# A change to a kernel

A Trainium2 kernel in Tile. Each change is traced through the code before it is run; then its result is given, and at the end why.

## The inputs

From the reference program:

~~~python
D_MODEL = 1024
BATCH = 1
SEQ = 2048
DEPTH = 1
N_META = 16
SSM_WIDTH = D_MODEL // 2
SSM_GROUP = 16
SSM_GROUPS = SSM_WIDTH // SSM_GROUP
SSM_STATE = 64
MLSTM_WIDTH = D_MODEL // 2
MLSTM_HEADS = 4
MLSTM_HEAD_DIM = MLSTM_WIDTH // MLSTM_HEADS
MLSTM_CHUNK = 64
QK_CONV = 4
FFN_DIM = 2816
FFN_CONV = 3
NORM_EPS = 1e-6
PAD_LOG_INPUT_GATE = -1e4
IN_WIDTHS = (SSM_WIDTH, MLSTM_WIDTH, MLSTM_WIDTH, MLSTM_WIDTH, MLSTM_WIDTH, MLSTM_HEADS, MLSTM_HEADS, D_MODEL, D_MODEL)
IN_SPLITS = tuple(int(s) for s in np.cumsum(IN_WIDTHS)[:-1])
N_IN = int(sum(IN_WIDTHS))
kernel_name = 'hybrid_s5_mlstm_gated_trunk'
~~~

The reference program's inputs, by name, type and shape:

~~~text
x: float32 [1, 2048, 1024]
meta_tokens: float32 [16, 1024]
g_mix_pre: float32 [1, 1024]
g_mix_post: float32 [1, 1024]
w_in: float32 [1, 1024, 4616]
b_gates: float32 [1, 8]
ssm_lambda_re: float32 [1, 32, 64]
ssm_lambda_im: float32 [1, 32, 64]
ssm_b_re: float32 [1, 32, 64, 16]
ssm_b_im: float32 [1, 32, 64, 16]
ssm_c_re: float32 [1, 32, 16, 64]
ssm_c_im: float32 [1, 32, 16, 64]
ssm_d: float32 [1, 32, 16]
ssm_log_dt: float32 [1, 32]
w_ssm_glu: float32 [1, 512, 512]
w_qk_conv: float32 [1, 4, 1024]
b_qk_conv: float32 [1, 1024]
g_head_norm: float32 [1, 512]
w_branch_ssm: float32 [1, 512, 1024]
w_branch_mlstm: float32 [1, 512, 1024]
w_out: float32 [1, 1024, 1024]
g_ffn_pre: float32 [1, 1024]
g_ffn_post: float32 [1, 1024]
w_ffn_gate: float32 [1, 1024, 2816]
w_ffn_up: float32 [1, 1024, 2816]
w_ffn_conv: float32 [1, 3, 2816]
b_ffn_conv: float32 [1, 2816]
w_ffn_down: float32 [1, 2816, 1024]
~~~

## The kernel

This version passes the check below. Parts that the changes do not touch are left out, as marked.

~~~python
import math
from contextlib import ExitStack
import concourse.bass as bass
import concourse.tile as tile
from concourse import mybir
from concourse._compat import with_exitstack
from concourse.masks import make_identity
F32 = mybir.dt.float32
F32R = mybir.dt.float32r
I32 = mybir.dt.int32
AF = mybir.ActivationFunctionType
ALU = mybir.AluOpType
PSUM = bass.MemoryType.PSUM
DRAM = bass.MemoryType.DRAM
L = 2064
NM = 16
D = 1024
KD = 8
FF = 2816
NF = 22
EPS = 1e-6
MAGIC = 12582912.0
NEG = -1e30
C8 = 258
PS_BUFS = {"mm": 2, "ac": 4, "tp": 2}
OB = 10
QK_GAIN = 4.0 * math.sqrt(128.0)
class Small:
    def __init__(self, pl, prefix, bufs):
        self.pl, self.prefix, self.bufs = pl, prefix, bufs
    def tile(self, shape, dt, tag, name):
        return self.pl.tile(shape, dt, tag=self.prefix + tag, name=name, bufs=self.bufs)
def tok_tiles():
    yield 0, 0, NM
    for i in range(16):
        yield i + 1, NM + 128 * i, 128
# ... lines 37 to 46 left out
):
    nc = tc.nc
    S, V, G, P, T = nc.scalar, nc.vector, nc.gpsimd, nc.sync, nc.tensor
    def pool(stack, name, bufs=1, side=None, space=None):
        kw = {}
        if side:
            kw["side"] = side
        if space is not None:
            kw["space"] = space
        return stack.enter_context(tc.tile_pool(name=name, bufs=bufs, reuse_waits="tile", **kw))
    dp = pool(ctx, "scratch", space=DRAM)
    u_d = dp.tile([32, 8, 16, C8], F32, name="u_d")
    rs_d = dp.tile([17, 128], F32, name="rs_d")
    v_d = dp.tile([L, 512], F32, name="v_d")
    qk_d = dp.tile([8, 128, L], F32, name="qk_d")
    o_d = dp.tile([4, 128, L], F32, name="o_d")
    gab_d = dp.tile([16, 128, L], F32, name="gab_d")
    yb_d = dp.tile([L, 512], F32, name="yb_d")
    ys_d = dp.tile([32, 16, 8, C8], F32, name="ys_d")
    nmx_d = dp.tile([68, 128], F32, name="nmx_d")
    h1_d = dp.tile([L, D], F32, name="h1_d")
    h2_d = dp.tile([128, KD, L], F32, name="h2_d")
    o3_d = dp.tile([512, D], F32, name="o3_d")
    t13_d = dp.tile([128, 4, 1024], F32, name="t13_d")
    t42_d = dp.tile([128, 4, 1024], F32, name="t42_d")
    y_d = dp.tile([NF, 128, 2048], F32, name="y_d")
    s_d = dp.tile([8, 4, 128, 11, 128], F32, name="s_d")
    wt_d = dp.tile([2, 4, 128, 11, 256], F32, name="wt_d")
    yo_d = dp.tile([16, 128, 512], F32, name="yo_d")
    win_d = dp.tile([8, 128, 512], F32, name="win_d")
    tt_d = dp.tile([8, 128, 512], F32, name="tt_d")
    wo1_d = dp.tile([8, 128, 512], F32, name="wo1_d")
    e_d = dp.tile([8, 128, 4 * 66], F32, name="e_d")
    const = pool(ctx, "const")
    ident = const.tile([128, 128], F32, name="ident")
    make_identity(nc, ident)
    neghalf = const.tile([128, 8], F32, name="neghalf")
    V.memset(neghalf, -0.5)
    S.activation(neghalf[:, 1:2], neghalf[:, 0:1], AF.Copy)
    def bcast_row(dst, src_row):
        P.dma_start(out=dst, in_=src_row.partition_broadcast(dst.shape[0]))
    def rstd_of(pl, ssq, rows, n, scale):
        ms = pl.tile([128, n], F32, tag="ms", name="ms")
        V.tensor_scalar(ms[:rows], ssq[:rows], scale, EPS, ALU.mult, ALU.add)
        rs = pl.tile([128, n], F32, tag="rs", name="rs")
        G.tensor_tensor(rs[:rows], ms[:rows], neghalf[:rows, :n], ALU.pow)
        return rs
    g3 = const.tile([128, KD], F32, name="g3")
    halo = const.tile([128, NF, 2], F32, name="halo")
    cwf = const.tile([128, NF, 3], F32, name="cwf")
    cbf = const.tile([128, NF], F32, name="cbf")
    def ffn_constants():
        P.dma_start(out=g3, in_=g_ffn_pre)
        P.dma_start(out=cwf, in_=conv_f)
        P.dma_start(out=cbf, in_=b_f)
    def norm_rows(t, pl, t0, rows, post=None):
# ... lines 103 to 105 left out
        else:
            P.dma_start(out=xt, in_=x[t0 - NM:t0 - NM + 128, :])
            P.dma_start(out=hs, in_=o3_d[t0 - NM - 1536:t0 - NM - 1408, :])
            sq = pl.tile([128, 1], F32, tag="sqo", name="sqo")
# ... lines 110 to 114 left out
        ssq = pl.tile([128, 1], F32, tag="ssq", name="ssq")
# ... lines 116 to 118 left out
    def norm_cols(t, t0, rows):
        xt, hs = t[:, 0:D], t[:, D:2 * D]
        hr = xt.rearrange("p (k t) -> p k t", k=KD)
        per = 4 if rows > 64 else 8
        for q in range(8 // per):
            tp = pst("tp", [128, per, rows])
            for j in range(per):
                k = q * per + j
                T.transpose(tp[:, j, :], hs[:rows, k * 128:(k + 1) * 128], ident[:rows, :rows])
            ks = slice(q * per, q * per + per)
            V.tensor_tensor(hr[:, ks, :rows], tp, g3[:, ks].unsqueeze(2).to_broadcast([128, per, rows]), ALU.mult)
        P.dma_start(out=h2_d[:, :, t0:t0 + rows], in_=hr[:, :, :rows])
    def split_w(pl, ws, n, scale=1.0):
        wh = pl.tile([128, n], F32R, tag="wh", name="wh")
        wl = pl.tile([128, n], F32R, tag="wl", name="wl")
        S.activation(wh, ws, AF.Copy, scale=scale)
        if scale == 1.0:
            V.tensor_tensor(wl, ws, wh.bitcast(F32), ALU.subtract)
        else:
            V.scalar_tensor_tensor(wl, ws, scale, wh.bitcast(F32), ALU.mult, ALU.subtract)
        return wh, wl
    def load_w(pl, src, n, scale=1.0):
        ws = pl.tile([128, n], F32, tag="ws", name="ws")
        P.dma_start(out=ws, in_=src)
        wh, wl = split_w(pl, ws, n, scale)
        kt = n // 128
        r = "p (k f) -> p k f"
        return wh.rearrange(r, k=kt), wl.rearrange(r, k=kt)
    def mm3(ps, lh, ll, rh, rl, first, last):
        T.matmul(out=ps, lhsT=lh, rhs=rh, start=first, stop=False)
        T.matmul(out=ps, lhsT=lh, rhs=rl, start=False, stop=False)
        T.matmul(out=ps, lhsT=ll, rhs=rh, start=False, stop=last)
    def mm3x(ps, lh, ll, rh, rl, first, last):
        T.matmul(out=ps, lhsT=lh, rhs=rh, start=first, stop=False, skip_group_check=True)
        T.matmul(out=ps, lhsT=lh, rhs=rl, start=False, stop=False, skip_group_check=True)
        T.matmul(out=ps, lhsT=ll, rhs=rh, start=False, stop=last, skip_group_check=True)
    TN = [(0, 414), (414, 414), (828, 412), (1240, 412), (1652, 412)]
# ... lines 156 to 158 left out
    def pst(tag, shape):
        return psp.tile(shape, F32, tag=tag, name=tag, bufs=PS_BUFS[tag])
# ... lines 161 to 164 left out
    hTh = hp.tile([128, KD, L], F32R, name="hTh")
    hTl = hp.tile([128, KD, L], F32R, name="hTl")
    G_t = gp.tile([128, 17, 8], F32, name="G_t")
    V.memset(G_t, 0.0)
    RS = gp.tile([128, 17], F32, name="RS")
    V.memset(RS, 1.0)
    rb = gp.tile([128, L], F32, name="rb")
    tiles = list(tok_tiles())
    with ExitStack() as phV:
# ... lines 174 to 176 left out
        g1 = ap_.tile([128, KD], F32, name="g1", bufs=1)
        P.dma_start(out=g1, in_=g_mix_pre)
        vh1 = [dw.tile([128, D], F32R, tag="wh", name="vh1") for _ in range(2)]
        vl1 = [dw.tile([128, D], F32R, tag="wl", name="vl1") for _ in range(2)]
        vh0 = uw.tile([128, KD, 264], F32R, name="vh0")
        vl0 = uw.tile([128, KD, 264], F32R, name="vl0")
        wg = uw.tile([128, KD, 8], F32, name="wg")
        def split(hi, lo, w):
            S.activation(hi, w, AF.Copy)
            V.tensor_tensor(lo, w, hi.bitcast(F32), ALU.subtract)
        def v_weights(k):
            pl_, tag = (dw, "ws") if k < 4 else (ap_, "xt")
            ws = pl_.tile([128, D], F32, tag=tag, name="uws").rearrange("p (k n) -> p k n", k=2)
            P.dma_start(out=ws, in_=w_v[k * 128:(k + 2) * 128, :].rearrange("(k p) n -> p k n", k=2))
            split(vh0[:, k:k + 2, 8:264], vl0[:, k:k + 2, 8:264], ws[:, :, 0:256])
            v1 = lambda t: t[k // 4].rearrange("p (k n) -> p k n", k=4)[:, k % 4:k % 4 + 2]
            split(v1(vh1), v1(vl1), ws[:, :, 256:512])
        def h_piece(c0, n, k0, nk):
            xs = ap_.tile([128, 576], F32, tag="xs", name="xs", bufs=3)[:, :nk * n].rearrange("p (k c) -> p k c", k=nk)
            P.dma_start(out=xs, in_=h0_t[k0 * 128:(k0 + nk) * 128, c0:c0 + n].rearrange("(k p) c -> p k c", k=nk))
            for i in range(nk):
                k = k0 + i
                dh, dl = hTh[:, k, c0:c0 + n], hTl[:, k, c0:c0 + n]
                S.activation(dh, xs[:, i], AF.Copy, scale=g1[:, k:k + 1])
                V.scalar_tensor_tensor(dl, xs[:, i], g1[:, k:k + 1], dh.bitcast(F32), ALU.mult, ALU.subtract)
        def token_scale(i, t0, rows):
            xt = ap_.tile([128, D], F32, tag="xt", name="xt")
            P.dma_start(out=xt[:rows], in_=meta[0:NM, :] if i == 0 else x[t0 - NM:t0 - NM + 128, :])
            ssq = ap_.tile([128, 1], F32, tag="ssq", name="ssq")
            S.activation(xt[:rows], xt[:rows], AF.Square, accum_out=ssq[:rows])
            ms = ap_.tile([128, 1], F32, tag="ms", name="ms")
            V.tensor_scalar(ms[:rows], ssq[:rows], 1.0 / D, EPS, ALU.mult, ALU.add)
            G.tensor_tensor(RS[:rows, i:i + 1], ms[:rows], neghalf[:rows, 0:1], ALU.pow)
        def v_tile(i, t0, rows):
            R = slice(0, rows)
# ... lines 212 to 217 left out
            ev = uw.tile([128, 520], F32, tag="uev", name="uev", bufs=2)
# ... lines 219 to 225 left out
        P.dma_start(out=wg, in_=w_g.rearrange("(k p) n -> p k n", k=KD))
# ... lines 227 to 245 left out
        rsr = uw.tile([17, 128], F32, name="rsr", bufs=1)
        V.tensor_copy(rsr, tpr)
        P.dma_start(out=rs_d, in_=rsr)
        bcast_row(rb[:, 0:NM], rs_d[0:1, 0:NM])
        P.dma_start(out=rb[:, NM:L], in_=rs_d[1:17, :].rearrange("a t -> (a t)").partition_broadcast(128))
    def v_round(pl, dst, src):
        V.tensor_scalar(dst, src, MAGIC, None, ALU.add)
        V.tensor_scalar(dst, dst, MAGIC, None, ALU.subtract)
    def v_exp(pl, xin, n, pre):
        def t(nm, dt=F32):
            return pl.tile([128, n], dt, tag=pre + nm, name=pre + nm)
# ... lines 257 to 271 left out
        for src in (n1, nn):
# ... lines 273 to 277 left out
    def v_sincos(pl, th, n, pre):
        def t(nm):
            return pl.tile([128, n], F32, tag=pre + nm, name=pre + nm)
# ... lines 281 to 304 left out
    def dense_tiles(m, pieces=TN, tags=("mm",)):
        wh, wl = load_w(dw, w_m[m], D)
        for i, (n0, n) in enumerate(pieces):
            ps = pst(tags[i % len(tags)], [128, n])
            for k in range(KD):
                mm3(ps, wh[:, k], wl[:, k], hTh[:, k, n0:n0 + n], hTl[:, k, n0:n0 + n], k == 0, k == KD - 1)
            yield n0, n, ps
    TG = [(NM - 2 + 410 * i, 410) for i in range(5)]
    def dense_gate(m, pl, dst):
        for n0, n, ps in dense_tiles(m, TG):
            ev = pl.tile([128, 414], F32, tag="ev", name="ev")
            V.tensor_tensor(ev[:, :n], ps, rb[:, n0:n0 + n], ALU.mult)
            S.activation(ev[:, :n], ev[:, :n], AF.Tanh, scale=0.5)
            P.dma_start(out=dst[:, n0:n0 + n], in_=ev[:, :n])
    def dense_u(m, pl):
        for n0, n, ps in dense_tiles(28 + m, [(344 * i, 344) for i in range(6)], ("ac", "mm")):
            if n0 % 1032 == 0:
                ut = pl.tile([128, 8, 129], F32, tag="ut", name="ut")
            c0 = (n0 % 1032) // 8
            V.tensor_tensor(ut[:, :, c0:c0 + 43], ps.rearrange("p (c j) -> p j c", j=8),
                            rb[:, n0:n0 + n].rearrange("p (c j) -> p j c", j=8), ALU.mult)
            if n0 % 1032 == 688:
                h0 = n0 // 1032 * 129
                for g in range(8):
                    P.dma_start(out=u_d[m * 8 + g, :, :, h0:h0 + 129].rearrange("j h c -> h j c"),
                                in_=ut[g * 16:(g + 1) * 16])
    def ssm(pl):
        def load_blk(blk):
            wi = pl.tile([128, 4, 128], F32, tag="wi", name="wi")
            tt = pl.tile([128, 4, 128], F32, tag="tt", name="tt")
            w1 = pl.tile([128, 4, 128], F32, tag="w1", name="w1")
            et = pl.tile([128, 4, 66], F32, tag="et", name="et", bufs=2)
            for dst, src in ((wi, win_d), (tt, tt_d), (w1, wo1_d)):
                P.dma_start(out=dst.rearrange("p g c -> p (g c)"), in_=src[blk])
            P.dma_start(out=et.rearrange("p g a -> p (g a)"), in_=e_d[blk])
            ug = pl.tile([128, 4, C8], F32, tag="ug", name="ug", bufs=2)
            P.dma_start(out=ug, in_=u_d[blk * 4:blk * 4 + 4].rearrange("g j h c -> (j h) g c"))
            return wi, tt, w1, et, ug
        nxt = load_blk(0)
        for blk in range(8):
            wi, tt, w1, et, ug = nxt
            for g in range(4):
                cc = pl.tile([128, 17, 16], F32, tag="cc", name="cc", bufs=2)
                ss = pl.tile([128, 17, 16], F32, tag="ss", name="ss", bufs=2)
                tb = pl.tile([128, 17, 16], F32, tag="tb", name="tb")
# ... lines 350 to 362 left out
                vs = pl.tile([128, C8], F32, tag="vs", name="vs")
                S.activation(vs[0:64], vp[64:128], AF.Copy)
                S.activation(vs[64:128], vp[0:64], AF.Copy)
                a1 = pl.tile([128, C8], F32, tag="a1", name="a1", bufs=2)
# ... lines 367 to 369 left out
                xr = pl.tile([128, C8], F32, tag="xr", name="xr")
                V.tensor_tensor_scan(xr, R8[:, blk * 4 + g:blk * 4 + g + 1].to_broadcast([128, C8]), a1, 0.0,
                                     ALU.mult, ALU.add)
                xc = pl.tile([128, C8], F32, tag="xc", name="xc", bufs=2)
                xs = pl.tile([128, C8], F32, tag="xs", name="xs", bufs=2)
# ... lines 375 to 383 left out
                yo = pl.tile([128, C8], F32, tag="yo", name="yo", bufs=3)
# ... lines 385 to 388 left out
    def dense_qk(m, pl, wt, bt):
        prev = None
        for n0, n, ps in dense_tiles(m):
            buf = pl.tile([128, 3 + 414], F32, tag="buf", name="buf", bufs=3)
# ... lines 393 to 398 left out
            c = pl.tile([128, 414], F32, tag="c", name="c", bufs=2)
# ... lines 400 to 402 left out
            t = pl.tile([128, 414], F32, tag="t", name="t", bufs=2)
# ... lines 404 to 406 left out
    def mlstm(pl):
        ghb = pl.tile([128, 512], F32, tag="ghb", name="ghb", bufs=1)
# ... lines 409 to 411 left out
        for c, t0, rows in tok_tiles():
            qt = pl.tile([128, 4, 128], F32, tag="qt", name="qt")
            kt = pl.tile([128, 4, 128], F32, tag="kt", name="kt")
            vt = pl.tile([128, 4, 129], F32, tag="vt", name="vt")
            nm = pl.tile([128, 4, 128], F32, tag="nm", name="nm")
            R = slice(0, rows)
# ... lines 418 to 427 left out
            arg = pl.tile([128, 4, 128], F32, tag="arg", name="arg")
# ... lines 429 to 435 left out
            kw = pl.tile([128, 4, 128], F32, tag="kw", name="kw")
            V.tensor_tensor(kw[R], tp, colv(W_t)[R].unsqueeze(2).to_broadcast([rows, 4, 128]), ALU.mult)
            if cst is not None:
                qs = pl.tile([128, 4, 128], F32, tag="qs", name="qs")
# ... lines 440 to 442 left out
            ssq = pl.tile([128, 4], F32, tag="ssq", name="ssq")
            dn = pl.tile([128, 4], F32, tag="dn", name="dn")
            junk = pl.tile([128, 128], F32, tag="junk", name="junk")
# ... lines 446 to 460 left out
            ms = pl.tile([128, 4], F32, tag="ms", name="ms")
# ... lines 462 to 464 left out
            rs = pl.tile([128, 4], F32, tag="rs", name="rs")
            G.tensor_tensor(rs[R], ms[R], neghalf[R, 0:4], ALU.pow)
            V.tensor_tensor(rs[R], rs[R], dn[R], ALU.mult)
            yb = pl.tile([128, 512], F32, tag="yb", name="yb")
# ... lines 469 to 472 left out
            if c < 16:
                cn = pl.tile([128, 4, 129], F32, tag="cst", name="cst")
# ... lines 475 to 491 left out
    A_t = gp.tile([128, 68], F32, name="A_t")
    W_t = gp.tile([128, 68], F32, name="W_t")
    EM_t = gp.tile([128, 68], F32, name="EM_t")
    DM_t = gp.tile([128, 2, 68], F32, name="DM_t")
    mask = gp.tile([128, 128], F32, name="mask")
# ... lines 497 to 499 left out
    with ExitStack() as phG:
        gw = pool(phG, "gwork", side="right")
        bg = gw.tile([128, 8], F32, name="bg")
        bcast_row(bg, b_gates)
        gb_ = gw.tile([128, 8, 17], F32, name="gb_")
# ... lines 505 to 507 left out
        naf = gw.tile([128, 68], F32, name="naf")
        V.scalar_tensor_tensor(naf, f, -1.0, f, ALU.mult, ALU.min)
        e = v_exp(gw, naf, 68, "ge")
        s = gw.tile([128, 68], F32, name="s")
# ... lines 512 to 514 left out
        s2 = gw.tile([128, 68], F32, name="s2")
        V.tensor_tensor(s2, s, s, ALU.mult)
        q = gw.tile([128, 68], F32, name="q")
# ... lines 518 to 521 left out
        lf = gw.tile([128, 4, 17], F32, name="lf")
        li = gw.tile([128, 4, 17], F32, name="li")
# ... lines 524 to 527 left out
        for r0, c0, c1 in ((128, 1, 17), (NM, 0, 1)):
# ... lines 529 to 534 left out
        lr = gw.tile([68, 2, 128], F32, name="lr")
        V.tensor_copy(lr, tpr)
        zr = gw.tile([68, 128], F32, name="zr")
        V.memset(zr, 0.0)
        b = gw.tile([68, 128], F32, name="b")
        V.tensor_tensor_scan(b, lr[:, 1, :], zr, 0.0, ALU.add, ALU.add)
        A = gw.tile([68, 128], F32, name="A")
        V.tensor_tensor(A, lr[:, 0, :], b, ALU.subtract)
        cm = gw.tile([68, 128], F32, name="cm")
# ... lines 544 to 547 left out
        row = gw.tile([1, 2, 68], F32, name="row")
        V.tensor_copy(row, tpc)
        mrow = gw.tile([1, 4, 18], F32, name="mrow")
# ... lines 551 to 554 left out
        row2 = gw.tile([1, 3, 4, 17], F32, name="row2")
# ... lines 556 to 559 left out
        ones = gw.tile([1, 128], F32, name="ones")
# ... lines 561 to 569 left out
        mcs = gw.tile([68, 2], F32, name="mcs")
        V.tensor_copy(mcs, mc)
        nmE = gw.tile([68, 1], F32, name="nmE")
        V.tensor_scalar(nmE, mcs[:, 1:2], -1.0, None, ALU.mult)
        mx = gw.tile([68, 128], F32, name="mx")
        V.tensor_scalar(mx, cm, mcs[:, 0:1], None, ALU.max)
        nmx = gw.tile([68, 128], F32, name="nmx")
        V.tensor_scalar(nmx, mx, -1.0, None, ALU.mult)
        P.dma_start(out=nmx_d, in_=nmx)
        em = gw.tile([68, 128], F32, name="em")
        V.tensor_tensor(em, b, mx, ALU.add)
        S.activation(em, em, AF.Exp, scale=-1.0)
        V.tensor_scalar(em, em, QK_GAIN, None, ALU.mult)
        wr = gw.tile([68, 128], F32, name="wr")
        S.activation(wr, A, AF.Exp, bias=nmE)
# ... lines 585 to 591 left out
    R8 = gp.tile([128, 32], F32, name="R8")
    with ExitStack() as phS:
        sp = pool(phS, "sprep")
        def t32(nm):
            return sp.tile([128, 32], F32, tag=nm, name=nm)
        lre, lim, ldt = t32("lre"), t32("lim"), t32("ldt")
        P.dma_start(out=lre, in_=lam_re)
        P.dma_start(out=lim, in_=lam_im)
        P.dma_start(out=ldt, in_=log_dt)
        sg = sp.tile([128, 1], F32, name="sg")
        V.memset(sg[0:64], 1.0)
        V.memset(sg[64:128], -1.0)
        nsg = sp.tile([128, 1], F32, name="nsg")
# ... lines 605 to 612 left out
        sn, cs = v_sincos(sp, th, 32, "sc")
        def bc(a, n=16):
            return a.unsqueeze(2).to_broadcast([128, 32, n])
        def cmul_into(pl, oc, os_, ac, as_, bc_, bs_, n):
            u = pl.tile([128, 32, 8], F32, tag="cmu", name="cmu", bufs=2)[:, :, 0:n]
            V.tensor_tensor(oc, ac, bc_, ALU.mult)
            V.tensor_tensor(u, as_, bs_, ALU.mult)
            V.tensor_tensor(oc, oc, u, ALU.subtract)
            u = pl.tile([128, 32, 8], F32, tag="cmu", name="cmu", bufs=2)[:, :, 0:n]
            V.tensor_tensor(os_, ac, bs_, ALU.mult)
            V.tensor_tensor(u, as_, bc_, ALU.mult)
            V.tensor_tensor(os_, os_, u, ALU.add)
        def powers(pl, Xc, Xs, top):
            n = 1
            while n < top:
                m = min(n, top - n)
                bcv = lambda a: a[:, :, n:n + 1].to_broadcast([128, 32, m])
                cmul_into(pl, Xc[:, :, n + 1:n + m + 1], Xs[:, :, n + 1:n + m + 1], Xc[:, :, 1:m + 1],
                          Xs[:, :, 1:m + 1], bcv(Xc), bcv(Xs), m)
                n += m
# ... lines 633 to 635 left out
        with ExitStack() as phE:
            ep = pool(phE, "eprep")
            Eo = ep.tile([128, 32, 66], F32, name="Eo")
# ... lines 639 to 656 left out
        Pc = sw.tile([128, 32, 9], F32, name="Pc")
        Ps = sw.tile([128, 32, 9], F32, name="Ps")
# ... lines 659 to 662 left out
        den, t1, t2 = t32("den"), t32("t1"), t32("t2")
# ... lines 664 to 680 left out
        Pcr = sw.tile([128, 32, 8], F32, name="Pcr")
        Psr = sw.tile([128, 32, 8], F32, name="Psr")
# ... lines 683 to 685 left out
        def big(nm, tag):
            return sw.tile([128, 32, 16], F32, tag=tag, name=nm)
        Bt, Bs, w1 = big("Bt", "x0"), big("Bs", "x1"), big("w1", "x2")
        bb, bs, Ct, Cs = big("bb", "bb"), big("bs", "bs"), big("Ct", "Ct"), big("Cs", "Cs")
        for dst, src in ((Bt, sb), (Bs, sb_sw), (Ct, sc), (Cs, sc_sw)):
# ... lines 691 to 698 left out
        CA = big("CA", "x0")
        V.tensor_scalar(CA, Ct, sg, None, ALU.mult)
        shf = sw.tile([128, 240], F32, name="shf")
# ... lines 702 to 705 left out
        P.dma_start(out=dcol[112:128, :], in_=ssm_d)
        dd = big("dd", "x2")
        V.tensor_tensor(dd, bc(dcol), ident[:, 112:128].unsqueeze(1).to_broadcast([128, 32, 16]), ALU.mult)
        for blk in range(8):
            gs = slice(blk * 4, blk * 4 + 4)
            shp = [128, 4, 8, 16]
            def pw(a, j0):
                return a[:, gs, j0:j0 + 8].unsqueeze(3).to_broadcast(shp)
            def col(a):
                return a[:, gs, :].unsqueeze(2).to_broadcast(shp)
            def comb(dst, pa, ca, pb, cb, eng):
                tmp = sw.tile(shp, F32, tag="cmb", name="cmb")
                eng.tensor_tensor(dst, pa, ca, ALU.mult)
                eng.tensor_tensor(tmp, pb, cb, ALU.mult)
                eng.tensor_tensor(dst, dst, tmp, ALU.subtract)
            WB = sw.tile(shp, F32, tag="WB", name="WB")
            comb(WB, pw(Pcr, 0), col(bb), pw(Psr, 0), col(bs), V)
            W1 = sw.tile([128, 4, 16, 8], F32, tag="W1", name="W1")
# ... lines 724 to 731 left out
            wi = sw.tile([128, 512], F32, tag="wi0", name="wi")
            S.activation(wi, tpw.rearrange("p g c -> p (g c)"), AF.Copy)
            P.dma_start(out=win_d[blk], in_=wi)
            if blk % 2 == 0:
                ks = sw.tile([128, 2, 4, 16], F32, tag="ks", name="ks")
            V.tensor_tensor(ks[:, blk % 2], kp, dd[:, gs, :], ALU.add)
            if blk % 2:
# ... lines 739 to 745 left out
                for b2 in range(2):
                    ttt = sw.tile([128, 4, 16, 8], F32, tag="ttt", name="ttt")
# ... lines 748 to 758 left out
    with ExitStack() as ph:
        pl = pool(ph, "qk", bufs=1)
        wt = pl.tile([128, 8, 4], F32, name="wt")
        bt = pl.tile([128, 8], F32, name="bt")
        P.dma_start(out=wt, in_=conv_qk)
        P.dma_start(out=bt, in_=b_qk)
# ... lines 765 to 770 left out
    def mk_tile(dt=F32):
        return mk.tile([128, 4 * 520], dt, tag="mk", name="mk", bufs=3)
# ... lines 773 to 782 left out
    def tr4(src, t0, rows):
        yt = cz.tile([128, 520], F32, tag="ya", name="yt", bufs=2)[:, :512]
        P.dma_start(out=yt[:rows], in_=src[t0:t0 + rows, :])
        tp = pst("tp", [128, 4, rows])
        for j in range(4):
            T.transpose(tp[:, j, :], yt[:rows, j * 128:(j + 1) * 128], ident[:rows, :rows])
        return tp
    def front_a(b):
        cs, nc_ = (1, 65) if b == 0 else (2 + 64 * b, 64)
# ... lines 792 to 796 left out
        for m in range(4):
            yt = cz.tile([128, 520], F32, tag="ya", name="ya", bufs=2).rearrange("p (j c) -> p j c", j=8)
# ... lines 799 to 814 left out
    c1 = pool(phH, "c1", side="right")
    cr = pool(phC, "cr")
    cp = pool(phC, "cp")
    g2b = cp.tile([128, D], F32, name="g2b")
    bcast_row(g2b, g_mix_post)
    def t4(i):
        return c1.tile([128, 4, 514], F32R, tag=f"t{i}", name=f"t{i}")
    yb2, y2 = {}, {}
    def glu(b):
# ... lines 824 to 826 left out
        for m in range(4):
# ... lines 828 to 830 left out
            for p0, pn in pieces:
# ... lines 832 to 834 left out
                tg = cr.tile([128, 512], F32, tag="tg", name="tg", bufs=2)
# ... lines 836 to 840 left out
    def front_b(b):
        ts, n, pieces, rowt = blkC[b]
        ybh, ybl = t4(6), t4(7)
        for c0, rows in rowt:
            cl = slice(c0, c0 + rows)
            ot = cz.tile([128, 4, 128], F32, tag="ot", name="ot", bufs=3)
            P.dma_start(out=ot[:, :, :rows], in_=o_d[:, :, ts + c0:ts + c0 + rows].rearrange("m p t -> p m t"))
            tp = tr4(yb_d, ts + c0, rows)
            V.scalar_tensor_tensor(ot[:, :, :rows], ot[:, :, :rows], 1.0, tp, ALU.add, ALU.mult)
            S.activation(ybh[:, :, cl], ot[:, :, :rows], AF.Copy)
            V.tensor_tensor(ybl[:, :, cl], ot[:, :, :rows], ybh[:, :, cl].bitcast(F32), ALU.subtract)
        yb2[b] = (ybh, ybl)
    mg = {}
    def branches(b):
# ... lines 855 to 858 left out
        for m in range(8):
            bah, bal = load_w(dw, w_ba[m], D, 0.25)
            (bh, bl), (ah, al) = ((bah[:, i:i + 4], bal[:, i:i + 4]) for i in (0, 4))
            gat = cr.tile([128, 2, 514], F32, tag="gat", name="gat", bufs=2)
# ... lines 863 to 881 left out
    def out_proj(b):
# ... lines 883 to 885 left out
        for nh in range(2):
# ... lines 887 to 889 left out
            for k in range(KD):
                if k % 2 == 0:
                    ws = dw.tile([128, D], F32, tag="ws", name="ws")
# ... lines 893 to 900 left out
            for i, (c0, rows) in enumerate(rowt):
                o = cp.tile([128, 512], F32, tag="o0", name="o0", bufs=OB)
# ... lines 903 to 910 left out
    def out_post(b, i):
        ts, n, pieces, rowt = blkC[b]
        c0, rows = rowt[i]
        o2 = [op[b][i, nh] for nh in range(2)]
        ssq = cp.tile([128, 2], F32, tag="ssq2", name="ssq2", bufs=4)
        for nh in range(2):
            jk = cp.tile([128, 512], F32, tag="jk", name="jk", bufs=2)
            S.activation(jk[:rows], o2[nh][:rows], AF.Square, accum_out=ssq[:rows, nh:nh + 1])
        sq = cp.tile([128, 1], F32, tag="sq", name="sq", bufs=4)
        V.tensor_tensor(sq[:rows], ssq[:rows, 0:1], ssq[:rows, 1:2], ALU.add)
        rs = rstd_of(cp, sq, rows, 1, 1.0 / D)
        src = meta[14:16, :] if rows == 2 else x[ts + c0 - NM:ts + c0 - NM + rows, :]
        for hh in range(2):
            cs_ = slice(hh * 512, hh * 512 + 512)
            xt = cp.tile([128, 512], F32, tag="xh", name="xh", bufs=3)
# ... lines 926 to 930 left out
    def norm_block(b, pl):
        for c0, rows in blkC[b][3]:
            t = mk_tile()
            norm_rows(t, pl, blkC[b][0] + c0, rows)
            norm_cols(t, blkC[b][0] + c0, rows)
    WX = (514, 512)
    def op_load(p, hf, half):
        w = WX[p]
        t = mk_tile()[:, 0:4 * w].rearrange("p (k c) -> p k c", k=2)
        ks = slice(4 * half + 2 * hf, 4 * half + 2 * hf + 2)
        if p == 0:
            G.memset(t[:, :, 0:2], 0.0)
            P.dma_start(out=t[:, :, 2:2 * w], in_=h2_d[:, ks, 14:14 + 2 * w - 2])
        else:
            P.dma_start(out=t, in_=h2_d[:, ks, 1040:1040 + 2 * w])
        return t[:, :, 0:w], t[:, :, w:2 * w]
    def op_split(op, p, hf, src):
        hi, lo = (o[:, 2 * hf:2 * hf + 2, 0:WX[p]] for o in op)
        S.activation(hi, src, AF.Copy)
        V.tensor_tensor(lo, src, hi.bitcast(F32), ALU.subtract)
# ... lines 951 to 963 left out
    def ops_second(p, op, last):
        op.update({5: (t4(8), t4(9)), 4: (t4(10), t4(11)), 3: last()})
        for hf in range(2):
            b11, b12 = op_load(p, hf, 0)
            b21, b22 = op_load(p, hf, 1)
            V.tensor_tensor(b11, b12, b11, ALU.subtract)
            op_split(op[5], p, hf, b11)
            V.tensor_tensor(b12, b22, b11, ALU.subtract)
            V.tensor_tensor(b21, b21, b12, ALU.subtract)
            op_split(op[4], p, hf, b21)
            op_split(op[3], p, hf, b22)
    def sums_piece(hf):
        t1, t2 = (mk_tile()[:, 0:2048].rearrange("p (k c) -> p k c", k=2) for _ in range(2))
        for t, k0 in ((t1, 2 * hf), (t2, 4 + 2 * hf)):
# ... lines 978 to 987 left out
    def op_again(n, op, tiles):
        src = {1: h2_d[:, 0:4, 1040:1552], 2: h2_d[:, 4:8, 1040:1552], 3: h2_d[:, 4:8, 1552:2064],
               5: t13_d[:, :, 0:512], 7: t13_d[:, :, 512:1024], 4: t42_d[:, :, 0:512], 6: t42_d[:, :, 512:1024]}[n]
        t = mk_tile()[:, 0:2048].rearrange("p (k c) -> p k c", k=4)
        P.dma_start(out=t, in_=src)
        op[n] = tiles
        for hf in range(2):
            op_split(op[n], 1, hf, t[:, 2 * hf:2 * hf + 2])
    def down_weight_sums(nh, k):
        kn = min(2, 11 - k)
# ... lines 998 to 1009 left out
        for b in range(4):
            P.dma_start(out=wt_d[nh, b, :, k:k + kn, :], in_=t[:, :, b])
    def down_input_sums(p, m):
        t = mk_tile()[:, 0:2048]
        for h in range(2):
            P.dma_start(out=t[:, h * 1024:h * 1024 + 1024], in_=y_d[m + 11 * h, :, p * 1024:(p + 1) * 1024])
        yield
        a11, a21, a12, a22 = (t[:, i * 512:i * 512 + 512] for i in range(4))
        V.tensor_tensor(a22, a21, a22, ALU.add)
        V.tensor_tensor(a21, a11, a21, ALU.subtract)
        V.tensor_tensor(a11, a22, a11, ALU.subtract)
        V.tensor_tensor(a12, a12, a11, ALU.subtract)
        yield
        for i, a in enumerate((a11, a21, a12, a22)):
            P.dma_start(out=s_d[p * 4:p * 4 + 4, i, :, m, :].rearrange("j p t -> p j t"),
                        in_=a.rearrange("p (j t) -> p j t", j=4))
    def weight_op(out_, n, pl, tag, src):
        t = pl.tile([128, 2, 512], F32R, tag=tag, name=f"w{n}")
        S.activation(t[:, 0], src, AF.Copy)
        V.tensor_tensor(t[:, 1], src, t[:, 0].bitcast(F32), ALU.subtract)
        out_[n] = t.rearrange("p a (k f) -> p a k f", k=4)
    def weights_first(m, s):
        wg = dw.tile([128, D], F32, tag="ws", name="wg")
        P.dma_start(out=wg, in_=w_gate[m])
        wu = dw.tile([128, D], F32, tag="ws", name="wu")
        P.dma_start(out=wu, in_=w_up[m])
        a11, a12, a21, a22 = wg[:, 0:512], wg[:, 512:D], wu[:, 0:512], wu[:, 512:D]
# ... lines 1037 to 1066 left out
    w0 = weights_first(0, [cz.tile([128, 520], F32, tag="ya", name="s", bufs=2)[:, 0:512] for _ in range(2)]
                       + [cz.tile([128, 512], F32, tag="ot", name="s", bufs=3)])
# ... lines 1069 to 1073 left out
    def q4(i):
        return hq.tile([128, 4, 514], F32R, tag=f"q{i}", name=f"q{i}")
# ... lines 1076 to 1079 left out
    def weights(m):
        return weights_first(m, [du.tile([128, 512], F32, tag=f"s{i}", name=f"s{i}") for i in (1, 2, 3)])
    def weights_second(out_, s1, s2, a11, a12, a21, a22):
        weight_op(out_, 5, dx, "w5", s1)
        weight_op(out_, 4, dx, "w4", a22)
        s4 = du.tile([128, 512], F32, tag="s3", name="s4")
        V.tensor_tensor(s4, a12, s2, ALU.subtract)
        weight_op(out_, 3, dx, "w3", s4)
        return out_
    def ffn_unit(p, m, op, wt, then=None):
        w = WX[p]
        gp_ = du.tile([128, 1028], F32, tag="gp", name="gp")
# ... lines 1092 to 1095 left out
        def piece(p0, pn):
            def prod(ps, n, first):
                for k in range(4):
                    mm3x(ps, wt[n][:, 0, k], wt[n][:, 1, k], op[n][0][:, k, p0:p0 + pn], op[n][1][:, k, p0:p0 + pn],
                         first and k == 0, k == 3)
            A, B = pst("ac", [128, pn]), pst("mm", [128, pn])
            u1 = du.tile([128, 512], F32, tag="u1", name="u1", bufs=2)[:, 0:pn]
            u2 = dx.tile([128, 512], F32, tag="u2", name="u2", bufs=2)[:, 0:pn]
            u3 = dx.tile([128, 512], F32, tag="u3", name="u3", bufs=2)[:, 0:pn]
# ... lines 1105 to 1112 left out
            yield
# ... lines 1114 to 1116 left out
            C = pst("ac", [128, pn])
# ... lines 1118 to 1139 left out
        for o0, o1 in ((0, xe), (xe, 1024)):
            c = dx.tile([128, 514], F32, tag="cc", name="cc", bufs=3)[:, 0:o1 - o0]
# ... lines 1142 to 1145 left out
            for at, u, pn in ups:
                a, e = max(at, 0), at + pn
                if o0 <= a and e <= o1:
                    V.tensor_tensor(c[:, a - o0:e - o0], c[:, a - o0:e - o0], u[:, a - at:pn], ALU.mult)
            P.dma_start(out=y_d[m, :, p * 1024 + o0:p * 1024 + o1], in_=c)
    s1, s2 = (du.tile([128, 512], F32, tag=f"s{i}", name=f"s{i}") for i in (1, 2))
# ... lines 1152 to 1157 left out
    wsum, piece_at = list(range(12)), [None]
    def piece_turn(new):
        if piece_at[0]:
            next(piece_at[0], None)
        piece_at[0] = new
        if new:
            next(new)
    def piece_sums():
        if piece_at[0]:
            next(piece_at[0])
    def turn():
        nxt.append(weights(0))
        for i, n in enumerate((1, 6, 2, 7)):
            op_again(n, op1, (t4(2 * i), t4(2 * i + 1)))
# ... lines 1172 to 1197 left out
    ORDER = (1, 6, 2, 7, 5, 4, 3)
    wmain, wrest = {}, {}
    def down_src(nh, n, k0, k1):
        if n in (1, 2, 3):
            r0 = 11 * (n > 1)
            c0 = nh * 512 + 256 * (n == 3)
            return w_down[(r0 + k0) * 128:(r0 + k1) * 128, c0:c0 + 256].rearrange("(k p) n -> p k n", k=k1 - k0)
        return wt_d[nh, {5: 0, 7: 1, 4: 2, 6: 3}[n], :, k0:k1, :]
    def places(n):
        i = ORDER.index(n)
        pair = (t4(2 * i), t4(2 * i + 1)) if i < 6 else (q4(0), q4(1))
        wmain[n] = [t.rearrange("p a b -> p (a b)")[:, 0:2048] for t in pair]
    def split(hi, lo, raw):
        S.activation(hi, raw, AF.Copy)
        V.tensor_tensor(lo, raw, hi.bitcast(F32), ALU.subtract)
    def main_split(n, h, raw):
        split(*(t[:, h * 1024:h * 1024 + 1024] for t in wmain[n]), raw)
    def turn_down():
        for n in ORDER[:6]:
            t = mk_tile()[:, 0:2048]
            P.dma_start(out=t.rearrange("p (k n) -> p k n", k=8), in_=down_src(0, n, 0, 8))
            places(n)
            for h in range(2):
                main_split(n, h, t[:, h * 1024:h * 1024 + 1024])
    for m in range(NF):
        if m:
            wt = weights_second(*weights(m))
        i = m - 1 if m < 12 else m - 12
        piece_turn(down_input_sums(int(m >= 12), i) if m else None)
        ffn_unit(1, m, op1, wt, turn_down if m == NF - 1 else None)
        piece_sums()
    piece_turn(None)
    phX.close()
    phM.close()
    phW.close()
    if stop == "D":
        return
    dn = pool(ctx, "dn")
    PR = [(nh, j, n) for nh in range(2) for j in range(8) for n in ORDER]
    raw_of, st_of = {}, {}
    def raw_tile():
        return dn.tile([128, 1408], F32, tag="raw", name="raw", bufs=3)
    def st_load(i):
        if i >= len(PR):
            return
        nh, j, n = PR[i]
        raw_of[i] = raw_tile()
        dst = raw_of[i].rearrange("p (m t) -> p m t", m=11)
        if n in (1, 2, 4):
            c0 = j // 4 * 1024 + j % 4 * 128 + 512 * (n == 4)
            m0 = 11 * (n != 1)
            P.dma_start(out=dst, in_=y_d[m0:m0 + 11, :, c0:c0 + 128].rearrange("m p t -> p m t"))
        else:
            P.dma_start(out=dst, in_=s_d[j, {6: 0, 7: 1, 3: 2, 5: 3}[n]])
    turn_ = [0]
    def st_split(i):
        if i >= len(PR):
            return
        turn_[0] += 1
        st = dn.tile([128, 2, 1408], F32R, tag=f"st{turn_[0] % 2}", name="st")
        split(st[:, 0], st[:, 1], raw_of.pop(i))
        st_of[i] = st.rearrange("p a (m t) -> p a m t", m=11)
    def main_piece(nh, n, h):
        raw = raw_tile()[:, 0:1024]
        P.dma_start(out=raw.rearrange("p (k n) -> p k n", k=4), in_=down_src(nh, n, 4 * h, 4 * h + 4))
        if h == 0:
            places(n)
        main_split(n, h, raw)
    def rest_piece(nh, n):
        raw = raw_tile()[:, 0:768]
        P.dma_start(out=raw.rearrange("p (k n) -> p k n", k=3), in_=down_src(nh, n, 8, 11))
        wrest[n] = dn.tile([128, 2, 768], F32R, tag=f"x{n}", name=f"x{n}")
        split(wrest[n][:, 0], wrest[n][:, 1], raw)
    def last_sums():
        t1, t2 = (raw_tile()[:, 0:1024] for _ in range(2))
        for h, t in ((0, t1), (1, t2)):
            P.dma_start(out=t, in_=y_d[10 + 11 * h, :, 1024:2048])
        a11, a21, a12, a22 = t1[:, 0:512], t1[:, 512:1024], t2[:, 0:512], t2[:, 512:1024]
        V.tensor_tensor(a22, a21, a22, ALU.add)
        V.tensor_tensor(a21, a11, a21, ALU.subtract)
        V.tensor_tensor(a11, a22, a11, ALU.subtract)
        V.tensor_tensor(a12, a12, a11, ALU.subtract)
        for i, a in enumerate((a11, a21, a12, a22)):
            P.dma_start(out=s_d[4:8, i, :, 10, :].rearrange("j p t -> p j t"),
                        in_=a.rearrange("p (j t) -> p j t", j=4))
    def moving(n, part, k):
        if k < 8:
            return wmain[n][part][:, k * 256:k * 256 + 256]
        return wrest[n][:, part, (k - 8) * 256:(k - 7) * 256]
    def half_gains(nh):
        g = dn.tile([128, 512], F32, tag="g4", name="g4")
        bcast_row(g, g_ffn_post[:, nh * 512:(nh + 1) * 512])
        return g
    sq4 = {}
    later = []
    def down_unit(nh, j, g4):
        tl = (j // 4 * 8 + j % 4, j // 4 * 8 + j % 4 + 4)
        o = [dn.tile([128, 512], F32, tag="o", name="o", bufs=3) for _ in range(2)][::-1]
        if nh == 0:
            for t in tl:
                sq4[t] = dn.tile([128, 4], F32, tag=f"sq{t}", name="sq4")
        def prod(ps, n, first):
            i = PR.index((nh, j, n))
            st_load(i + 3)
            for f in before(i):
                f()
            st_split(i + 1)
            st = st_of.pop(i)
            for k in range(11):
                mm3x(ps, st[:, 0, k], st[:, 1, k], moving(n, 0, k), moving(n, 1, k), first and k == 0, k == 10)
            if n in (1, 3):
                while later:
                    later.pop(0)()
        def done(row, col, src):
            dst = o[row][:, col * 256:col * 256 + 256]
            jk = pst("tp", [128, 256])
            S.activation(jk, src, AF.Square, accum_out=sq4[tl[row]][:, nh * 2 + col:nh * 2 + col + 1])
            V.tensor_tensor(dst, src, g4[:, col * 256:col * 256 + 256], ALU.mult)
        A, B = pst("ac", [128, 256]), pst("mm", [128, 256])
# ... lines 1317 to 1325 left out
        C = pst("ac", [128, 256])
# ... lines 1327 to 1339 left out
        else:
            for t, ot in zip(tl, o):
                later.append(lambda t=t, ot=ot: P.dma_start(out=yo_d[t], in_=ot))
    def finish(t, o1):
        sm = dn.tile([128, 1], F32, tag="sm", name="sm", bufs=2)
        V.tensor_reduce(out=sm, in_=sq4[t], op=ALU.add, axis=mybir.AxisListType.X)
        rs = rstd_of(Small(dn, "r", 2), sm, 128, 1, 1.0 / D)
        y0 = dn.tile([128, 512], F32, tag="y0", name="y0")
        P.dma_start(out=y0, in_=yo_d[t])
        for hh, src in ((1, o1), (0, y0)):
            cs_ = slice(hh * 512, hh * 512 + 512)
            ht = dn.tile([128, 512], F32, tag="ht", name="ht")
            P.dma_start(out=ht, in_=h1_d[NM + t * 128:NM + (t + 1) * 128, cs_])
            V.scalar_tensor_tensor(src, src, rs, ht, ALU.mult, ALU.add)
            later.append(lambda cs_=cs_, src=src: P.dma_start(out=out[t * 128:(t + 1) * 128, cs_], in_=src))
    first_i, last_i = PR.index((0, 7, 1)), PR.index((1, 0, 1))
    def before(i):
        nh, j, n = PR[i]
        f = []
        if i < 6:
            q = ORDER[i + 1]
            f = [lambda: rest_piece(0, q)]
            if i in (3, 4):
                f.append(lambda: main_piece(0, 3, i - 3))
        elif i in (9, ):
            f = [last_sums]
        elif first_i < i < last_i + 7:
            f = second[cut[i - first_i - 1]:cut[i - first_i]]
        return f
    second = [f for n in ORDER for f in (lambda n=n: main_piece(1, n, 0), lambda n=n: main_piece(1, n, 1),
                                         lambda n=n: rest_piece(1, n))]
    cut = [0, 0, 2, 3, 5, 6, 8, 9, 12, 14, 16, 18, 21, 21]
    st_load(0)
    st_split(0)
    st_load(1)
    st_load(2)
    rest_piece(0, 1)
    g4 = half_gains(0)
    for nh in range(2):
# ... lines 1379 to 1391 left out
    def stat(mat, k):
        n = mat.shape[1] // 128
        return mat.reshape(k, 128, n, 128).transpose(2, 1, 0, 3).reshape(n, 128, k * 128)
# ... lines 1395 to 1397 left out
    st = lambda p, s: np.concatenate([p, s], axis=0)
# ... lines 1399 to 1434 left out
def kernel(**inputs):
# ... lines 1436 to 1442 left out
    for name, a in layouts(inputs).items():
        a = _np.ascontiguousarray(a)
        arrays[f"in_{name}_dram"] = a
        args.append(nc.dram_tensor(f"in_{name}_dram", a.shape, _mybir.dt.from_np(a.dtype), kind="ExternalInput").ap())
    args.append(nc.dram_tensor("out_0_dram", (2048, 1024), _mybir.dt.float32, kind="ExternalOutput").ap())
# ... lines 1448 to 1452 left out
~~~

## The check

Each version is built for the chip and then run in the instruction-level simulator with its race detector on. The run must end, and the outputs must be finite and agree with the reference within bounds. A version can fail by a data race, a semaphore race, a deadlock, NaN or inf, wrong values, a read of memory that it has not written, or a refusal by the build. The simulator fills memory that was never written with NaN and refuses most reads of bytes that still belong to an earlier tile. Tile gives a tile its slot at its first write; tiles of one tag take their slots in the order in which the code first writes them, while other ready work may be reordered; a deadlock over slots is found when the kernel is built. The race detector takes semaphore waits and drains, with what follows from them, as order. Queue order serves between TensorE's matmuls and transposes, except in the row-tile case below; on another engine it does not order a compute instruction's write after an earlier compute instruction's read, whatever the distance. It also counts as data races, when nothing orders them, two engines on one PSUM bank and 32-partition quadrant, reads included; two matmuls from different row tiles of one tiling mode into one bank and quadrant; and two Pool instructions in which different Q7 cores both read or both write the same 16 partitions, the cores being counted from each operand's start partition. A wait on an engine's compute instruction covers its earlier compute instructions. Most reads of SBUF or PSUM bytes last written under another tensor's name are refused, padding included.

## Change 1, to the kernel above

~~~diff
--- before.py
+++ after.py
@@ -1008,7 +1008,7 @@
         V.tensor_tensor(b21, b21, b22, ALU.subtract)
         yield
         for b in range(4):
-            P.dma_start(out=wt_d[nh, b, :, k:k + kn, :], in_=t[:, :, b])
+            S.dma_start(out=wt_d[nh, b, :, k:k + kn, :], in_=t[:, :, b])
     def down_input_sums(p, m):
         t = mk_tile()[:, 0:2048]
         for h in range(2):
@@ -1021,7 +1021,7 @@
         V.tensor_tensor(a12, a12, a11, ALU.subtract)
         yield
         for i, a in enumerate((a11, a21, a12, a22)):
-            P.dma_start(out=s_d[p * 4:p * 4 + 4, i, :, m, :].rearrange("j p t -> p j t"),
+            S.dma_start(out=s_d[p * 4:p * 4 + 4, i, :, m, :].rearrange("j p t -> p j t"),
                         in_=a.rearrange("p (j t) -> p j t", j=4))
     def weight_op(out_, n, pl, tag, src):
         t = pl.tile([128, 2, 512], F32R, tag=tag, name=f"w{n}")
@@ -1086,6 +1086,7 @@
         V.tensor_tensor(s4, a12, s2, ALU.subtract)
         weight_op(out_, 3, dx, "w3", s4)
         return out_
+    late_y = []
     def ffn_unit(p, m, op, wt, then=None):
         w = WX[p]
         gp_ = du.tile([128, 1028], F32, tag="gp", name="gp")
@@ -1110,6 +1111,8 @@
             yield
             prod(A, 2, False)
             S.activation(gp_[:, x0 + p0:x0 + p0 + pn], A, AF.Copy)
+            while late_y:
+                late_y.pop(0)()
             yield
             prod(B, 7, False)
             V.tensor_tensor(u3, B, u1, ALU.add)
@@ -1147,7 +1150,7 @@
                 a, e = max(at, 0), at + pn
                 if o0 <= a and e <= o1:
                     V.tensor_tensor(c[:, a - o0:e - o0], c[:, a - o0:e - o0], u[:, a - at:pn], ALU.mult)
-            P.dma_start(out=y_d[m, :, p * 1024 + o0:p * 1024 + o1], in_=c)
+            late_y.append(lambda o0=o0, o1=o1, c=c: S.dma_start(out=y_d[m, :, p * 1024 + o0:p * 1024 + o1], in_=c))
     s1, s2 = (du.tile([128, 512], F32, tag=f"s{i}", name=f"s{i}") for i in (1, 2))
     V.tensor_tensor(s1, w0[5], w0[6], ALU.add)
     V.tensor_tensor(s2, s1, w0[3], ALU.subtract)
@@ -1227,6 +1230,8 @@
         ffn_unit(1, m, op1, wt, turn_down if m == NF - 1 else None)
         piece_sums()
     piece_turn(None)
+    while late_y:
+        late_y.pop(0)()
     phX.close()
     phM.close()
     phW.close()
@@ -1235,51 +1240,63 @@
     dn = pool(ctx, "dn")
     PR = [(nh, j, n) for nh in range(2) for j in range(8) for n in ORDER]
     raw_of, st_of = {}, {}
-    def raw_tile():
-        return dn.tile([128, 1408], F32, tag="raw", name="raw", bufs=3)
-    def st_load(i):
-        if i >= len(PR):
-            return
-        nh, j, n = PR[i]
-        raw_of[i] = raw_tile()
-        dst = raw_of[i].rearrange("p (m t) -> p m t", m=11)
-        if n in (1, 2, 4):
-            c0 = j // 4 * 1024 + j % 4 * 128 + 512 * (n == 4)
-            m0 = 11 * (n != 1)
-            P.dma_start(out=dst, in_=y_d[m0:m0 + 11, :, c0:c0 + 128].rearrange("m p t -> p m t"))
-        else:
-            P.dma_start(out=dst, in_=s_d[j, {6: 0, 7: 1, 3: 2, 5: 3}[n]])
+    def raw_tile(n):
+        return dn.tile([128, 768], F32, tag="raw", name="raw", bufs=5)[:, 0:n]
+    nxt_load = [0]
+    def st_loads(upto):
+        while nxt_load[0] <= min(upto, len(PR) - 1):
+            i = nxt_load[0]
+            nxt_load[0] += 1
+            nh, j, n = PR[i]
+            raw_of[i] = []
+            for k0, k1 in ((0, 6), (6, 11)):
+                raw = raw_tile((k1 - k0) * 128)
+                raw_of[i].append(raw)
+                dst = raw.rearrange("p (m t) -> p m t", m=k1 - k0)
+                if n in (1, 2, 4):
+                    c0 = j // 4 * 1024 + j % 4 * 128 + 512 * (n == 4)
+                    m0 = 11 * (n != 1)
+                    P.dma_start(out=dst, in_=y_d[m0 + k0:m0 + k1, :, c0:c0 + 128].rearrange("m p t -> p m t"))
+                else:
+                    P.dma_start(out=dst, in_=s_d[j, {6: 0, 7: 1, 3: 2, 5: 3}[n], :, k0:k1, :])
     turn_ = [0]
     def st_split(i):
         if i >= len(PR):
             return
         turn_[0] += 1
         st = dn.tile([128, 2, 1408], F32R, tag=f"st{turn_[0] % 2}", name="st")
-        split(st[:, 0], st[:, 1], raw_of.pop(i))
+        for raw, c0, c1 in zip(raw_of.pop(i), (0, 768), (768, 1408)):
+            split(st[:, 0, c0:c1], st[:, 1, c0:c1], raw)
         st_of[i] = st.rearrange("p a (m t) -> p a m t", m=11)
-    def main_piece(nh, n, h):
-        raw = raw_tile()[:, 0:1024]
-        P.dma_start(out=raw.rearrange("p (k n) -> p k n", k=4), in_=down_src(nh, n, 4 * h, 4 * h + 4))
-        if h == 0:
-            places(n)
-        main_split(n, h, raw)
-    def rest_piece(nh, n):
-        raw = raw_tile()[:, 0:768]
-        P.dma_start(out=raw.rearrange("p (k n) -> p k n", k=3), in_=down_src(nh, n, 8, 11))
-        wrest[n] = dn.tile([128, 2, 768], F32R, tag=f"x{n}", name=f"x{n}")
-        split(wrest[n][:, 0], wrest[n][:, 1], raw)
+    w_wait = []
+    def w_load(nh, n, part):
+        k0, k1 = ((0, 3), (3, 6), (6, 8), (8, 11))[part]
+        raw = raw_tile((k1 - k0) * 256)
+        P.dma_start(out=raw.rearrange("p (k n) -> p k n", k=k1 - k0), in_=down_src(nh, n, k0, k1))
+        w_wait.append((n, part, raw))
+    def w_splits():
+        while w_wait:
+            n, part, raw = w_wait.pop(0)
+            if part == 3:
+                wrest[n] = dn.tile([128, 2, 768], F32R, tag=f"x{n}", name=f"x{n}")
+                split(wrest[n][:, 0], wrest[n][:, 1], raw)
+                continue
+            if part == 0:
+                places(n)
+            cs = slice(part * 768, min(part * 768 + 768, 2048))
+            split(*(t[:, cs] for t in wmain[n]), raw)
     def last_sums():
-        t1, t2 = (raw_tile()[:, 0:1024] for _ in range(2))
-        for h, t in ((0, t1), (1, t2)):
-            P.dma_start(out=t, in_=y_d[10 + 11 * h, :, 1024:2048])
-        a11, a21, a12, a22 = t1[:, 0:512], t1[:, 512:1024], t2[:, 0:512], t2[:, 512:1024]
+        a11, a21, a12, a22 = (dn.tile([128, 512], F32, tag=tg, name=tg, bufs=nb)
+                              for tg, nb in (("y0", 1), ("ht", 1), ("o", 3), ("ls", 1)))
+        for h, c, t in ((0, 0, a11), (0, 1, a21), (1, 0, a12), (1, 1, a22)):
+            P.dma_start(out=t, in_=y_d[10 + 11 * h, :, 1024 + 512 * c:1536 + 512 * c])
         V.tensor_tensor(a22, a21, a22, ALU.add)
         V.tensor_tensor(a21, a11, a21, ALU.subtract)
         V.tensor_tensor(a11, a22, a11, ALU.subtract)
         V.tensor_tensor(a12, a12, a11, ALU.subtract)
         for i, a in enumerate((a11, a21, a12, a22)):
-            P.dma_start(out=s_d[4:8, i, :, 10, :].rearrange("j p t -> p j t"),
-                        in_=a.rearrange("p (j t) -> p j t", j=4))
+            later.append(lambda i=i, a=a: S.dma_start(out=s_d[4:8, i, :, 10, :].rearrange("j p t -> p j t"),
+                                                      in_=a.rearrange("p (j t) -> p j t", j=4)))
     def moving(n, part, k):
         if k < 8:
             return wmain[n][part][:, k * 256:k * 256 + 256]
@@ -1298,10 +1315,12 @@
                 sq4[t] = dn.tile([128, 4], F32, tag=f"sq{t}", name="sq4")
         def prod(ps, n, first):
             i = PR.index((nh, j, n))
-            st_load(i + 3)
+            st_split(i + 1)
+            w_splits()
+            turning = i < 7 or first_i <= i < last_i + 7
+            st_loads(i + 2 if turning else i + 3)
             for f in before(i):
                 f()
-            st_split(i + 1)
             st = st_of.pop(i)
             for k in range(11):
                 mm3x(ps, st[:, 0, k], st[:, 1, k], moving(n, 0, k), moving(n, 1, k), first and k == 0, k == 10)
@@ -1339,7 +1358,7 @@
             finish(tl[0], o[0])
         else:
             for t, ot in zip(tl, o):
-                later.append(lambda t=t, ot=ot: P.dma_start(out=yo_d[t], in_=ot))
+                later.append(lambda t=t, ot=ot: S.dma_start(out=yo_d[t], in_=ot))
     def finish(t, o1):
         sm = dn.tile([128, 1], F32, tag="sm", name="sm", bufs=2)
         V.tensor_reduce(out=sm, in_=sq4[t], op=ALU.add, axis=mybir.AxisListType.X)
@@ -1351,29 +1370,27 @@
             ht = dn.tile([128, 512], F32, tag="ht", name="ht")
             P.dma_start(out=ht, in_=h1_d[NM + t * 128:NM + (t + 1) * 128, cs_])
             V.scalar_tensor_tensor(src, src, rs, ht, ALU.mult, ALU.add)
-            later.append(lambda cs_=cs_, src=src: P.dma_start(out=out[t * 128:(t + 1) * 128, cs_], in_=src))
+            later.append(lambda cs_=cs_, src=src: S.dma_start(out=out[t * 128:(t + 1) * 128, cs_], in_=src))
     first_i, last_i = PR.index((0, 7, 1)), PR.index((1, 0, 1))
     def before(i):
         nh, j, n = PR[i]
         f = []
-        if i < 6:
-            q = ORDER[i + 1]
-            f = [lambda: rest_piece(0, q)]
-            if i in (3, 4):
-                f.append(lambda: main_piece(0, 3, i - 3))
-        elif i in (9, ):
+        if i < 5:
+            f = [lambda: w_load(0, ORDER[i + 2], 3)]
+            if i in (1, 2, 3):
+                f.append(lambda: w_load(0, 3, i - 1))
+        elif i == 9:
             f = [last_sums]
         elif first_i < i < last_i + 7:
             f = second[cut[i - first_i - 1]:cut[i - first_i]]
         return f
-    second = [f for n in ORDER for f in (lambda n=n: main_piece(1, n, 0), lambda n=n: main_piece(1, n, 1),
-                                         lambda n=n: rest_piece(1, n))]
-    cut = [0, 0, 2, 3, 5, 6, 8, 9, 12, 14, 16, 18, 21, 21]
-    st_load(0)
+    second = [lambda n=n, part=part: w_load(1, n, part) for n in ORDER for part in range(4)]
+    cut = [0, 2, 4, 6, 8, 10, 12, 14, 16, 19, 22, 25, 28, 28]
+    st_loads(0)
     st_split(0)
-    st_load(1)
-    st_load(2)
-    rest_piece(0, 1)
+    w_load(0, 1, 3)
+    w_load(0, 6, 3)
+    st_loads(1)
     g4 = half_gains(0)
     for nh in range(2):
         if nh:
~~~

### Trace

1. The diff, in order.
 - `down_weight_sums` and `down_input_sums`: the stores into `wt_d` and `s_d` move from P to S.
 - `late_y = []` is added; `piece` pops it after the copy of A into `gp_`; the tail of `ffn_unit` appends the `y_d` store of `c` (tag "cc", 3 slots) instead of issuing it; one more flush follows `piece_turn(None)`.
 - "raw" becomes 5 slots of 768 words (from 3 of 1408); `st_loads` issues two loads per product; `st_split` splits in two parts.
 - `main_piece`/`rest_piece` become `w_load`/`w_splits`, with parts (0,3), (3,6), (6,8), (8,11).
 - `last_sums` uses tags "y0", "ht", "o" and the new "ls", with its stores put in `later`.
 - `prod` is reordered; the stores to `yo_d` and `out` move to S; `before`, `second`, `cut` and the start-up are rewritten.

2. Stores on S. Is a plain copy legal from that queue? The Trainium skill's DMA page puts plain DMAs on SP or ACT alike, without cast. All tensors here are F32 and none is in PSUM. The page also says that two DMAs are ordered only by a completion semaphore. Tile generates that wait from the recorded accesses, for any pair where the write is traced before the read. So the queue change closes, provided that trace order is right. This makes the place where each deferred store is traced the thing to check.

3. Slots of "cc". A unit creates two `c` tiles and appends two stores. The next unit's `piece` pops both before that unit's tail writes its own `c` tiles, given that pieces run before the tail. Part of `ffn_unit` is left out. At most two old tiles and a third new one are in play, and the old stores are traced before the new first writes. The lambda binds `o0`, `o1` and `c` by default; `m` and `p` belong to that call's own frame, so the address is right. No slot cycle appears here.

4. Who reads `y_d` while a store is deferred? The main loop is:
 `i = m - 1 if m < 12 else m - 12`
 `piece_turn(down_input_sums(int(m >= 12), i) if m else None)`
 `ffn_unit(1, m, op1, wt, ...)`
 `piece_sums()`
 `piece_turn` ends with `if new: next(new)`, so the generator runs up to its first `yield` at once. That stretch is
 `P.dma_start(out=t[:, h * 1024:...], in_=y_d[m + 11 * h, :, p * 1024:(p + 1) * 1024])` for h = 0 and 1.

5. Trips by hand.
 - m = 1: p = 0, i = 0, rows 0 and 11, columns 0:1024. These are from the p = 0 pass, whose last pending stores (row 21) are popped no later than unit (1, 0). Ordered.
 - m = 11: p = 0, i = 10, rows 10 and 21, columns 0:1024. Row 21 was flushed in unit (1, 0). Ordered.
 - m = 12: p = 1, i = 0, rows 0 and 11, columns 1024:2048. Row 0 was appended in unit (1, 0) and popped in unit (1, 1). Row 11 was appended at the tail of unit (1, 11).
 - m = 21: p = 1, i = 9, rows 9 and 20; row 20 is that of unit (1, 20), again the unit just before.

6. Is row 11 flushed between the tail of unit (1, 11) and the load at m = 12? What runs between them is `piece_sums()` (the vector sums for i = 10), `weights_second(*weights(12))`, then `piece_turn`, which first advances the old generator (stores into `s_d`) and then starts the new one. The diff adds pops in only two places: inside `piece`, entered from `ffn_unit`, and after the loop. `ffn_unit(1, 12)` comes after `piece_turn`. Hence the load of `y_d[11, :, 1024:2048]` is traced while both stores of that region still sit in `late_y`. In the old code the P store stood at the end of the unit, before the load.

7. Could Tile still put the store first? It tracks dependencies in the order of tracing. It sees a read and later a write, and holds the S store behind the P load. The load therefore reads bytes for which no write has been issued: the p = 1 half of row 11 is written only by unit (1, 11), and `y_d` is a scratch tile with no other writer printed. This is no race, because Tile orders the pair, in the wrong direction. The bytes are never-written memory, which the simulator fills with NaN. If let through, they would pass through a21, a22, a11 and a12 into `s_d[4:8, ..., 0, :]` and the outputs. The same happens for every m from 12 to 21.

8. "raw" slots. At start: loads 0a, 0b; split 0; then w1, w6, 1a, 1b, four live. Product 0: the splits free all four, then 2a, 2b and the rest of 2 make three. Product 1: 3a, 3b, the rest of 7 and part 0 of 3 make four. Product 7: split 8, then 9 and 10 make four. In the second turn the cut steps are 2 or at most 3, so 2 + 3 = 5 slots. Every tile is split at the next product before new loads are traced, so the slots suffice. The cuts end at 28 = 7 × 4.

9. Weights and `last_sums`. `places(3)` occurs in product 2, and its parts 0, 1, 2 are split in products 2, 3, 4, with the rest in product 5, all before product 6. At i = 9, a12 takes an "o" slot; unit 0's two stores were popped after i = 7, so unit 1 has two slots. The `later` entries pop at i = 13, before the j = 4 loads near i = 26. `last_sums` reads rows 10 and 21 after the final flush. These close.

10. Space. "raw" goes from 16896 to 15360 B and "ls" adds 2048: +512 B. The dn tags sum to 95936 B; twelve t tiles give 98688; q0 and q1 give 16448; the constants about 1152; together 212224 B, against about 208 KiB. Pools in left-out lines cannot be added, so no refusal follows.

11. Weighing. The space total shows no overflow and the slots close. The load at m = 12 precedes the store of its own data on every schedule, since the trace order fixes it. The forecast is a read of scratch DRAM that was never written, with NaN as its consequence if the read itself is not refused.

Verdict before the run: it reads memory that it has not written, or goes out of bounds (chance of passing: 3 in 100).

### Result

The version produced NaN or inf.

~~~text
NonfiniteError: y_d_71 has 131072 nan elements, 100%
~~~

## Trying a fix

Steps 5 to 7 found this. `y_d_71` names the scratch `y_d`; 131072 = 128 × 1024 fits one load of `y_d[11, :, 1024:2048]` at m = 12. Its stores must be traced before `piece_turn`; popping them there when m >= 12 cures every later trip too.

~~~diff
--- before.py
+++ after.py
@@ -1227,4 +1227,6 @@
             wt = weights_second(*weights(m))
         i = m - 1 if m < 12 else m - 12
+        while m >= 12 and late_y:
+            late_y.pop(0)()
         piece_turn(down_input_sums(int(m >= 12), i) if m else None)
         ffn_unit(1, m, op1, wt, turn_down if m == NF - 1 else None)
~~~

From m = 12 on, both stores of the preceding unit are traced before the generator's loads, so the h = 1 load, which reads that unit's row, waits for them; up to m = 11 only rows already flushed are read. The stores stay on S and behind the weight splits, and no tile or slot is added. The new loading order in the down phase has not run yet; recounting its raw slots, weight splits and `last_sums` shows no fault, though left-out lines leave some risk. Chance of passing: 86 in 100.

The patched version passed the check.

The run confirms that tracing the stores before the loads from m = 12 on is enough for this check; the patched version was not run on a chip. The patch cures the fault. It gives up the deferral into the next unit's `piece` for the units (1, 11) to (1, 20). "Its stores must be traced before `piece_turn`" is too narrow: they must precede the load that `next(new)` issues, which could also move.

## Why change 1 failed

Tile records dependencies as accesses are traced, so a load of scratch DRAM waits only for stores traced before it; a store traced later is held behind the load. In the original kernel, with the same `i = m - 12`, the `y_d` store was issued at the end of each unit, ahead of the next `piece_turn`.

A chip would be harmed too. By the code and Tile's tracking, the load precedes the store there as well, so stale scratch would enter `s_d` (not run).

The trace in hindsight. The forecast of the trace was right. Step 6 decided it, by placing the `next(new)` load ahead of the pop in `ffn_unit(1, 12)`; step 7 added that Tile fixes the wrong direction.

One detail of step 7 is false. Row 11 is the h = 1 load and fills only a12 and a22, so `V.tensor_tensor(a21, a11, a21, ALU.subtract)` works on row 0 alone and stays finite; the NaN would pass through a22, a11 and a12. The forecast does not rest on it.

Step 8 also says that every tile is split at the next product before new loads are traced. That is false: product 7 loads the tiles of products 9 and 10, and those of 10 are split only in product 9, after product 8 has loaded those of 11. Four slots are then in use, so the five still suffice.

Step 3 relied on the partly left-out `ffn_unit` for pieces running before the tail, and step 10 could not count unseen pools. The patched version keeps the tags and slot counts of steps 3, 8 and 10 and passed, which settles both for the simulator's check.

To carry over. When a store to DRAM scratch is deferred into a list, check for each load of the bytes it writes that the flush is traced before it, including loads issued early by a generator's first `next`. By Tile's tracking, a load traced before its store is ordered before it.
